# A change to a kernel

A Trainium2 kernel in raw Bass. Each change is traced through the code before it is run; then its result is given, and at the end why.

## The inputs

From the reference program:

~~~python
D_MODEL = 1024
BATCH = 1
SEQ = 128
DEPTH = 2
DEC_BATCH = 1
DEC_SEQ = 512
PAST_LEN = 128
GRID_W = 64
N_EVEN = (DEPTH + 1) // 2
N_ODD = DEPTH // 2
EPS = 1e-6
Q_BLOCK = 128
ROPE_BASE = 10000.0
B_HEADS = 8
B_KV_HEADS = 2
B_HEAD_DIM = 64
A_HEADS = 4
A_QK_DIM = 64
A_V_DIM = 128
A_CHUNK = 64
EVEN_IN = B_HEADS * B_HEAD_DIM + 2 * B_KV_HEADS * B_HEAD_DIM + A_HEADS * (2 * A_QK_DIM + 2 * A_V_DIM) + 4 * A_HEADS
EVEN_MIX = B_HEADS * B_HEAD_DIM + A_HEADS * A_V_DIM
C_HEADS = 8
C_Q_LORA = 384
C_KV_LORA = 256
C_NOPE = 64
C_ROPE = 32
C_V = 64
D_RNN = 512
RG_BLOCKS = 8
RG_BW = D_RNN // RG_BLOCKS
RG_C = 8.0
CONV_W = 4
CONV_LEFT = 2
ODD_IN = C_Q_LORA + C_KV_LORA + C_ROPE + 2 * D_RNN
ODD_MIX = C_HEADS * C_V + D_RNN
N_EXPERTS = 16
EXPERT_FF = 512
EC_CAPACITY = 2
kernel_name = 'hybrid_diffusion_prefix_step'
~~~

The reference program's inputs, by name, type and shape:

~~~text
x_prompt: float32 [1, 128, 1024]
x_sample: float32 [1, 512, 1024]
state_mlstm_C: float32 [1, 1, 2, 4, 64, 128]
state_mlstm_n: float32 [1, 1, 2, 4, 64]
state_mlstm_m: float32 [1, 1, 2, 4]
cache_gqa_k: float32 [1, 1, 128, 2, 64]
cache_gqa_v: float32 [1, 1, 128, 2, 64]
cache_mla_ckv: float32 [1, 1, 128, 256]
cache_mla_krope: float32 [1, 1, 128, 32]
state_rglru_h: float32 [1, 1, 2, 512]
c: float32 [1, 1024]
c_ctx: float32 [1024]
norm1_w: float32 [2, 1024]
norm2_w: float32 [2, 1024]
final_norm_w: float32 [1024]
ada_w: float32 [2, 1024, 6144]
ada_b: float32 [2, 6144]
ev_w_in: float32 [1, 1024, 2320]
ev_w_out: float32 [1, 1024, 1024]
gqa_q_norm: float32 [1, 64]
gqa_k_norm: float32 [1, 64]
mlstm_gate_b: float32 [1, 16]
mlstm_norm_w: float32 [1, 512]
od_w_in: float32 [1, 1024, 1696]
od_w_out: float32 [1, 1024, 1024]
mla_q_norm: float32 [1, 384]
mla_kv_norm: float32 [1, 256]
mla_w_uq: float32 [1, 384, 768]
mla_w_ukv: float32 [1, 256, 1024]
rg_conv_w: float32 [1, 4, 512]
rg_conv_b: float32 [1, 512]
rg_wa: float32 [1, 2, 8, 64, 64]
rg_ba: float32 [1, 2, 512]
rg_wx: float32 [1, 2, 8, 64, 64]
rg_bx: float32 [1, 2, 512]
rg_lambda: float32 [1, 2, 512]
router_w: float32 [2, 1024, 16]
exp_w_gate: float32 [2, 16, 1024, 512]
exp_w_up: float32 [2, 16, 1024, 512]
exp_w_down: float32 [2, 16, 512, 1024]
~~~

## The kernel

This version passes the check below. Parts that the changes do not touch are left out, as marked.

~~~python
import itertools
import math
from contextlib import ExitStack
import concourse.bass as bass
from concourse import mybir
F32 = mybir.dt.float32
F32R = mybir.dt.float32r
U32 = mybir.dt.uint32
I32 = mybir.dt.int32
BF16 = mybir.dt.bfloat16
ALU = mybir.AluOpType
ACT = mybir.ActivationFunctionType
AX = mybir.AxisListType
P = 128
D = 1024
KD = D // P
NS, NP = 512, 128
NT = NS + NP
TILES = NT // P
ST = NS // P
PT = ST
# ... lines 22 to 37 left out
NE, FF = 16, 512
CAPS, CAPP = NS * 2 // NE, NP * 2 // NE
CAP = CAPS + CAPP
# ... lines 41 to 50 left out
    def link(self, ins):
        self(ins)
        self.wait()
class Carve:
    def __init__(self, ap, at=0):
        self.ap, self.at = ap, at
# ... lines 57 to 68 left out
def build(nc, A, O):
    ctx = ExitStack()
    with ctx:
        place = {}
        def sb(name, shape, dt=F32):
# ... lines 74 to 94 left out
        xr = sb("xr", [P, TILES, D])
        proj = sb("proj", [P, TILES, PROJ_W])
        ident = sb("ident", [P, P])
        small = sb("small", [P, 640])
        hold = sb("hold", [P, 2, D])
        psum = ctx.enter_context(nc.psum_tensor("psum", [P, 8, 512], F32))
        def bank(n, w=512):
            return psum[:, n, 0:w]
        def keep_busy(pe, n, b):
            for _ in range(n):
                pe.matmul(bank(b, P), ident[:, :], ident[:, :], start=True, stop=True)
# ... lines 106 to 118 left out
        xm = sb("xm", [P, 2, D])
# ... lines 120 to 164 left out
        one = R4(1)
# ... lines 166 to 198 left out
        def values_of(t, lo=0, n=AH):
            return proj[:, t, C_VA + 129 * lo:C_VA + 129 * (lo + n)].rearrange("p (h e) -> p h e", e=AV + 1)
        def front():
# ... lines 202 to 214 left out
            ROWS = 5 * KD
            MODT = (7, 0, 1, 6)
            ssq, rstd = small[:, 0:TILES], small[:, 8:8 + TILES]
# ... lines 218 to 262 left out
            with nc.Block("front") as block:
# ... lines 264 to 332 left out
                def _(pe):
# ... lines 334 to 378 left out
                    def gate(step):
# ... lines 380 to 445 left out
                def _(act):
# ... lines 447 to 476 left out
                    def gate(step):
# ... lines 478 to 499 left out
                    for what, n in plan:
# ... lines 501 to 507 left out
                        elif what == "apply":
# ... lines 509 to 513 left out
                            for k in range(4, KD):
                                ins = act.activation(xm[:, n % 2, k * P:(k + 1) * P], bank(5 + 2 * (n % 2))[:, (k - 4) * P:(k - 3) * P], ACT.Identity,
                                                     scale=modcol[:, 1, k, c:c + 1], bias=modcol[:, 0, k, c:c + 1])
# ... lines 517 to 537 left out
                def _(dve):
                    own = Steps(dve, s["own"])
# ... lines 540 to 561 left out
                    def weights_low(i):
                        raw, high, low = weights[i][0:3]
                        for k in range(0, KD, 2):
                            dve.wait_ge(s["whigh"], 4 * i + k // 2 + 1)
                            dve.tensor_tensor(low[:, k:k + 2, :], raw[:, k:k + 2, :], high[:, k:k + 2, :], ALU.subtract).then_inc(s["wlow"], 1)
# ... lines 567 to 580 left out
                            dve.tensor_scalar(proj[:, t, C_KA:C_KA + 256], src[:, 0:256], AQ ** -0.5, None, ALU.mult).then_inc(s["half"], 1)
                            ins = dve.tensor_copy(values_of(t, 0, 2)[:, :, 0:AV], src[:, 256:512].rearrange("p (h e) -> p h e", e=AV))
                        ins.then_inc(s["dve"], 1)
                    def gate(step):
# ... lines 585 to 616 left out
                            dve.sem_inc(s["S"], 1)
# ... lines 618 to 714 left out
                            dve.sem_inc(s["rows"], 1)
# ... lines 716 to 737 left out
        def mlstm():
# ... lines 739 to 742 left out
            E = s2(2, 2, 4, P)
# ... lines 744 to 756 left out
            sums = steps[:-2] + [(0, ST), (1, ST)]
# ... lines 758 to 763 left out
            with nc.Block("mlstm") as block:
# ... lines 765 to 878 left out
                def _(act):
                    def exponent(i, d):
                        t = order[i]
                        act.wait_ge(s["mask"], 2 * i + d + 1)
                        if i >= 2:
                            act.wait_ge(s["out"], 2 * (i - 2) + d + 1)
                        for n in range(4):
                            r, j = n // 2, n % 2
                            ex = act.activation(E[:, i % 2, d, n, :], psum[:, 2 + d, n * P:(n + 1) * P], ACT.Exp, bias=col(0, d, t, 2 * j + r))
                        ex.then_inc(s["E"], 1)
# ... lines 889 to 925 left out
                def _(dve):
                    own = Steps(dve, s["own"])
# ... lines 928 to 989 left out
                    last = TILES - 1
# ... lines 991 to 1021 left out
        def attention(name, heads, scale, q_of, k_of, v_of, slots, tmp, extra=None, short=0):
            s = {n: sem(f"{name}_{n}") for n in ("s", "max", "p", "sum", "n", "na", "t", "c0", "c1", "o", "out", "own", "halves")}
            extra = extra or {}
            NB = 5
            four = tmp(4, NT)
            Pb = [four[:, n, :] for n in range(4)] + [xm[:, 1, 0:NT]]
            mx, nb, rsum, rr = (small[:, 300 + 8 * i:300 + 8 * i + NB] for i in range(4))
# ... lines 1029 to 1032 left out
            HALF = NT // 2
# ... lines 1034 to 1038 left out
            def rows(u):
# ... lines 1040 to 1050 left out
            with nc.Block(name) as block:
# ... lines 1052 to 1105 left out
                def _(dve):
                    if "vector" in extra:
                        extra["vector"](dve)
                    own = Steps(dve, s["own"])
                    def take(pair):
# ... lines 1111 to 1144 left out
                def _(act):
                    if "scalar" in extra:
                        extra["scalar"](act)
                    for i in range(N + NB - 1):
# ... lines 1149 to 1161 left out
                        if 1 <= i <= N and by_act(i - 1):
                            u = i - 1
                            act.wait_ge(s["sum"], u + 1)
                            act.activation(Pb[u % NB], Pb[u % NB], ACT.Copy, scale=rr[:, u % NB:u % NB + 1]).then_inc(s["na"], 1)
# ... lines 1166 to 1184 left out
        idx = sb("idx", [CAP, NE], I32)
        gate = sb("gate", [CAP, NE])
# ... lines 1187 to 1190 left out
        def out_splits(l, s):
# ... lines 1192 to 1195 left out
            def vector_end(dve):
                for n, k in enumerate(SPLIT_FIRST[l]):
                    dve.wait_ge(s["high"], n + 1)
                    dve.tensor_tensor(wv_low[:, k, :], wv[:, k, :], wv_high[:, k, :], ALU.subtract).then_inc(s["low"], 1)
            return {"scalar_end": scalar_end, "vector_end": vector_end}
        def out_loads(l, w_out, s):
            def issue(sp, scored):
                sp.dma_start(wv, w_out.rearrange("(k p) n -> p k n", p=P)).then_inc(s["w"], 16)
                if l == 0:
                    for cond in range(2):
                        sp.dma_start(hold[:, cond, :], mod_rows[l, cond:cond + 1, 2 * D:3 * D].to_broadcast([P, D])).then_inc(s["gm"], 16)
                for t in range(TILES):
                    if l == 0:
                        sp.wait_ge(scored, TILES * (((t + 1) * D - 1) // NT + 1))
# ... lines 1210 to 1213 left out
                    sp.dma_start(xr[:, t, :], src).then_inc(s["x"], 16)
                if l:
                    for cond in range(2):
                        sp.dma_start(hold[:, cond, :], mod_rows[l, cond:cond + 1, 2 * D:3 * D].to_broadcast([P, D])).then_inc(s["gm"], 16)
# ... lines 1218 to 1224 left out
        NSLOT, NHIGH, HW = 8, 6, 2048
        SLOT_AT = (4, 5, 2, 3, 0, 1, 6, 7)
        span_of = {n: place[n] for n in ("ring", "xT", "xr")}
        assert span_of["xT"] == span_of["ring"] + 4 * 6 * 4096 and span_of["xr"] == span_of["xT"] + 4 * KD * NT
        wraw = [nc.alloc_sbuf_tensor_at(f"wraw{i}", [P, 4096], F32, offset=place["ring"] + 4 * 4096 * SLOT_AT[i]) for i in range(NSLOT)]
        wlow = [nc.alloc_sbuf_tensor_at(f"wlow{i}", [P, 4096], F32R, offset=place["ring"] + 4 * 4096 * SLOT_AT[i]) for i in range(NSLOT)]
        def load_weights(sp, l, m, ready):
            n, e = EXPERT_ORDER[m]
            src = A[EXPERT_W[n]][l, e].rearrange("(p k) n -> p (k n)", p=P)
            sp.dma_start(wraw[m % NSLOT][:, :], src).then_inc(ready[m % NSLOT], 16)
        def expert_semaphores(l):
            return [sem(f"x{l}_w{i}") for i in range(NSLOT)]
        def out_and_route(l, early, ready):
            s = {n: sem(f"o{l}_{n}") for n in ("mods", "mm", "gx", "x", "sq", "root", "own", "xm", "turned", "copied",
                                              "lg", "mx", "ex", "pt", "pown", "recip", "aff", "affT", "top", "it", "st", "row0", "row1", "stp", "rowp",
                                              "whigh", "wlow", "xhigh", "xlow", "mrow", "rwm", "shifted")}
            cs = Carve(projf)
            mods, nw = cs(2, 2, D), cs(D)
            junk = cs(D)
# ... lines 1244 to 1261 stand in the diff
                @block.sync
                def _(sp):
                    for j in range(2):
                        for cond in range(2):
                            at = KD * (2 * j + cond)
                            sp.dma_start(mrows[at:at + KD, :], mod_rows[l, cond, (4 - j) * D:(5 - j) * D].rearrange("(k p) -> k p", p=P)).then_inc(s["mrow"], 16)
                    sp.dma_start(mrows[4 * KD:5 * KD, :], A["norm2_w"][l].rearrange("(k p) -> k p", p=P)).then_inc(s["mrow"], 16)
                    for cond in range(2):
                        for j in range(2):
                            sp.dma_start(mods[:, cond, j, :], mod_rows[l, cond:cond + 1, (3 + j) * D:(4 + j) * D].to_broadcast([P, D])).then_inc(s["mods"], 16)
                    sp.dma_start(nw, A["norm2_w"][l:l + 1, :].to_broadcast([P, D])).then_inc(s["mods"], 16)
                    with nc.allow_non_contiguous_dma(reason="64-byte rows"):
                        sp.dma_start(rw, A["router_w"][l].rearrange("(k p) e -> p k e", p=P)).then_inc(s["mods"], 16)
# ... lines 1275 to 1280 left out
                    sp.dma_start(shift_v.rearrange("p c e -> p (c e)"), shift_rows[l:l + 1].rearrange("a c e -> a (c e)").to_broadcast([P, 2 * NE])).then_inc(s["mrow"], 16)
                    for t in range(ST):
                        sp.wait_ge(s["x"], 2 * (t + 1))
                        sp.dma_start(x_rows[t * P:(t + 1) * P, :], xr[:, t, :]).then_inc(s["st"], 16)
# ... lines 1285 to 1291 stand in the diff
                    sp.wait_ge(s["row1"], 16 * 2)
                    sp.wait_ge(s["stp"], 16)
                    sp.wait_ge(s["rowp"], 16)
                @block.tensor
                def _(pe):
                    def product(t, h, lo=0, hi=KD):
                        u = 2 * t + h
                        if lo == 0 and u >= 4:
                            pe.wait_ge(s["gx"], u - 3)
                        if lo == 0 and h == 0:
                            pe.wait_ge(s["xlow"], t + 1)
                        for at in range(lo, hi):
# ... lines 1304 to 1315 left out
                    def turn(t):
                        pe.wait_ge(s["x"], 2 * (t + 1))
                        for h in range(2):
                            if t >= 1:
                                pe.wait_ge(s["copied"], 2 * (t - 1) + h + 1)
                            for k in range(4):
                                mm = pe.transpose(bank(4 + h)[:, k * P:(k + 1) * P], xr[:, t, (4 * h + k) * P:(4 * h + k + 1) * P], ident[:, :])
                            mm.then_inc(s["turned"], 1)
                    def logits(t):
                        pe.wait_ge(s["copied"], 2 * t + 2)
                        dst = lg[0][:, t * NE:(t + 1) * NE] if t < ST else lg[1]
                        for k in range(KD):
                            mm = pe.matmul(dst, xT[:, k, t * P:(t + 1) * P], rwm[:, t // ST, k, :], start=(k == 0), stop=(k == KD - 1))
                        mm.then_inc(s["lg"], 1)
                    def turn_modulation():
                        pe.wait_ge(s["mrow"], 16 * 5)
                        pe.transpose(bank(6)[:, 0:5 * KD], mrows[0:5 * KD, :], ident[0:5 * KD, 0:5 * KD]).then_inc(s["shifted"], 1)
                    def shift_logits():
                        pe.wait_ge(s["rwm"], 1)
                        shift = mcol[:, 2 * KD:4 * KD].rearrange("p (c k) -> p c k", c=2)
                        for k in range(KD):
                            mm = pe.matmul(bank(6)[0:NE, 64:66], rw[:, k, :], shift[:, :, k], start=(k == 0), stop=(k == KD - 1))
# ... lines 1338 to 1350 stand in the diff
                        if t == 1:
                            shift_logits()
                        if t:
                            logits(t - 1)
                    product(PT, 0, 0, 3)
                    turn(ST - 1)
                    product(PT, 0, 3, 6)
                    logits(ST - 1)
                    product(PT, 0, 6, KD)
# ... lines 1360 to 1374 stand in the diff
                    def residual(t, h):
                        u = 2 * t + h
                        dve.wait_ge(s["mm"], u + 1)
                        dve.tensor_tensor(g, bank(u % 4), hold[:, t // ST, h * 512:(h + 1) * 512], ALU.mult).then_inc(s["gx"], 1)
                        dve.wait_ge(s["gx"], u + 1)
                        dve.tensor_tensor(xr[:, t, h * 512:(h + 1) * 512], xr[:, t, h * 512:(h + 1) * 512], g, ALU.add).then_inc(s["x"], 1)
                        dve.wait_ge(s["x"], u + 1)
                    def norm(t):
                        dve.wait_ge(s["root"], t + 1)
                        own.link(dve.reciprocal(rstd[:, t:t + 1], rstd[:, t:t + 1]))
                        if t >= 2:
                            dve.wait_ge(s[f"row{t % 2}"], 16 * (t // 2))
                        own.link(dve.scalar_tensor_tensor(out=xm[:, t % 2, :], in0=xr[:, t, :], scalar=rstd[:, t:t + 1], in1=mods[:, t // ST, 1, :],
# ... lines 1388 to 1425 stand in the diff
                        dve.tensor_tensor(wv_low[:, k, :], wv[:, k, :], wv_high[:, k, :], ALU.subtract).then_inc(s["wlow"], 1)
                    rows_low(1)
                    dve.wait_ge(early["gm"], 32)
                    dve.wait_ge(early["x"], 16 * TILES)
                    for t in range(ST):
                        residual(t, 0)
                        if 1 <= t < PT:
                            rows_low(t + 1)
                        residual(t, 1)
                        if t == 0:
                            dve.wait_ge(s["mods"], 16 * 6)
                            for cond in range(2):
                                own(dve.scalar_tensor_tensor(out=mods[:, cond, 1, :], in0=mods[:, cond, 1, :], scalar=1.0, in1=nw, op0=ALU.add, op1=ALU.mult))
                            dve.wait_ge(s["shifted"], 1)
                            own.link(dve.tensor_copy(mcol, bank(6)[:, 0:5 * KD]))
                            for cond in range(2):
                                m8 = mcol[:, KD * cond:KD * (cond + 1)]
                                own.link(dve.scalar_tensor_tensor(out=m8, in0=m8, scalar=1.0, in1=mcol[:, 4 * KD:5 * KD], op0=ALU.add, op1=ALU.mult))
                                ins = dve.tensor_tensor(rwm[:, cond], rw, m8.unsqueeze(2).to_broadcast([P, KD, NE]), ALU.mult)
                            ins.then_inc(s["rwm"], 1)
                        norm(t)
                        if t == 1:
                            dve.wait_ge(s["shifted"], 2)
                            dve.tensor_copy(shift_t[0:NE, :], bank(6)[0:NE, 64:66]).then_inc(s["rwm"], 1)
# ... lines 1450 to 1488 stand in the diff
                    def root(t):
                        act.wait_ge(s["x"], 2 * (t + 1))
                        act.activation(junk, xr[:, t, :], ACT.Square, accum_out=ssq[:, t:t + 1]).then_inc(s["sq"], 1)
                        act.wait_ge(s["sq"], t + 1)
                        act.activation(rstd[:, t:t + 1], ssq[:, t:t + 1], ACT.Sqrt, scale=1.0 / D, bias=EPS).then_inc(s["root"], 1)
                    def turn_copy(t):
                        for h in range(2):
                            act.wait_ge(s["turned"], 2 * t + h + 1)
                            if h == 0:
                                act.wait_ge(s["mm"], 2 * t + 2)
# ... lines 1499 to 1505 stand in the diff
                        act.activation(xh[:, t % 2], xT[:, :, t * P:(t + 1) * P], ACT.Copy).then_inc(s["xhigh"], 1)
                    rows_high(0)
                    for k in split_later:
                        act.activation(wv_high[:, k, :], wv[:, k, :], ACT.Copy).then_inc(s["whigh"], 1)
                    rows_high(1)
                    for t in range(TILES):
                        if 1 <= t < PT:
                            rows_high(t + 1)
                        if t:
                            turn_copy(t - 1)
# ... lines 1516 to 1535 stand in the diff
        pick_last, y_high, y_low = ring_r[:, 5120:5760], ring_r[:, 6408:7432], ring_r[:, 2560:3584]
        def last_result(pe, t, b):
            for h in range(2):
                part = slice(h * 512, (h + 1) * 512)
                pe.matmul(bank(b + h), pick_last[0:CAP, t * P:(t + 1) * P], y_high[0:CAP, part], start=True, stop=False)
                mm = pe.matmul(bank(b + h), pick_last[0:CAP, t * P:(t + 1) * P], y_low[0:CAP, part], start=False, stop=True)
            return mm
        def experts(l, ready, following, x_in):
            s = {n: sem(f"x{l}_{n}") for n in ("g2", "gat0", "gat1", "xT", "xH", "xL", "hs", "hid", "hT", "hH", "hL",
                                              "ys", "ye", "sc", "high", "low", "half", "mm", "ids", "idf", "lasthigh", "last")}
            M = len(EXPERT_ORDER)
            cs = Carve(projf)
            g2 = cs(D)
            xg = cs(2, D)
            hid = cs(FF)
            cr = Carve(proj_r, cs.at)
            xgT = cr(2, KD, CAP)
            high = [cr(HW) for _ in range(2)]
            high += [hold_r, xm_r, xr_r[:, TILES * D - HW:]]
# ... lines 1555 to 1559 left out
            def raw_of(m, h):
                return wraw[m % NSLOT][:, h * HW:(h + 1) * HW]
            def low_of(m, h):
                return wlow[m % NSLOT][:, h * HW:(h + 1) * HW]
            with nc.Block(f"experts_{l}") as block:
                @block.sync
# ... lines 1566 to 1572 stand in the diff
                    if following:
                        following["sync_first"](sp)
                    for m in range(NSLOT, M):
                        sp.wait_ge(s["mm"], m - NSLOT + 1)
# ... lines 1577 to 1580 left out
                    sp.dma_start(ids[0:CAP, :], A["token_ids"].to_broadcast([CAP, NT])).then_inc(s["ids"], 16)
                    sp.wait_ge(s["mm"], M)
                    sp.wait_ge(s["sc"], 16 * (NE - 1))
                    for t in range(TILES):
                        sp.dma_start(xr[:, t, :], x_rows[t * P:(t + 1) * P, :]).then_inc(x_in[t], 16)
                @block.gpsimd
                def _(pool):
                    def gather(e):
                        if e >= 2:
                            pool.wait_ge(s["xT"], 2 * (e - 1))
                        pool.indirect_dma_start(xg[0:CAP, e % 2, :], None, xm_rows,
                                                bass.IndirectOffsetOnAxis(ap=idx[:, e:e + 1], axis=0)).then_inc(s[f"gat{e % 2}"], 16)
                    def scatter(e):
                        pool.wait_ge(s["ys"], 2 * (e + 1))
                        if e == 0:
                            pool.wait_ge(s["g2"], 32)
                        pool.tensor_tensor(ye[0:CAP, :], ye[0:CAP, :], g2[0:CAP, :], ALU.mult).then_inc(s["ye"], 1)
# ... lines 1598 to 1609 left out
                def _(pe):
# ... lines 1611 to 1623 left out
                    def into_hidden(e, n):
# ... lines 1625 to 1631 left out
                        for h in range(2):
# ... lines 1633 to 1635 left out
                            if h == 0:
                                mm.then_inc(s["half"], 1)
# ... lines 1638 to 1645 left out
                    def down(e):
# ... lines 1647 to 1650 left out
                        for h in range(2):
# ... lines 1652 to 1655 left out
                            if h == 0:
                                mm.then_inc(s["half"], 1)
# ... lines 1658 to 1675 left out
                def _(act):
                    def weights_high(m):
                        act.wait_ge(ready[m % NSLOT], 16 * (m // NSLOT + 1))
                        for h in range(2):
                            if m >= 3:
                                act.wait_ge(s["mm"] if h else s["half"], m - 2)
                            act.activation(high_of(m, h), raw_of(m, h), ACT.Copy).then_inc(s["high"], 1)
                    def turn_high(e):
                        if e:
                            act.wait_ge(s["mm"], PLACE_OF[1, e - 1] + 1)
                        for h in range(2):
                            act.wait_ge(s["xT"], 2 * e + h + 1)
                            act.activation(xgT[:, 0, 4 * h:4 * h + 4, :], bank(h)[:, 0:4 * CAP].rearrange("p (k c) -> p k c", k=4), ACT.Copy).then_inc(s["xH"], 1)
                    def gate_hidden(e):
# ... lines 1690 to 1692 left out
                        act.activation(hid[0:CAP, :], bank(2)[0:CAP, :], ACT.Silu).then_inc(s["hs"], 1)
                    def hidden_high(e):
# ... lines 1695 to 1697 left out
                        act.activation(hidT[:, 0], bank(6)[:, 0:FB * CAP].rearrange("p (k c) -> p k c", k=FB), ACT.Copy).then_inc(s["hH"], 1)
                    def weigh(e):
# ... lines 1700 to 1702 left out
                        for c in range(2):
                            act.activation(ye[0:CAP, c * 512:(c + 1) * 512], bank(4 + c)[0:CAP, :], ACT.Copy, scale=gate[:, e:e + 1]).then_inc(s["ys"], 1)
# ... lines 1705 to 1723 left out
                        following["scalar_last"](act, s["mm"])
                    for c in range(2):
                        part = slice(c * 512, (c + 1) * 512)
                        act.wait_ge(s["last"], c + 1)
# ... lines 1728 to 1735 stand in the diff
                        for h in range(2):
                            dve.wait_ge(s["xH"], 2 * e + h + 1)
                            dve.tensor_tensor(xgT[:, 1, 4 * h:4 * h + 4, :], bank(h)[:, 0:4 * CAP].rearrange("p (k c) -> p k c", k=4),
                                              xgT[:, 0, 4 * h:4 * h + 4, :], ALU.subtract).then_inc(s["xL"], 1)
                    def hidden_low(e):
                        dve.wait_ge(s["hH"], e + 1)
                        dve.tensor_tensor(hidT[:, 1], bank(6)[:, 0:FB * CAP].rearrange("p (k c) -> p k c", k=FB), hidT[:, 0], ALU.subtract).then_inc(s["hL"], 1)
                    def hidden(e):
# ... lines 1744 to 1751 stand in the diff
                            weights_low(PLACE_OF[2, e - 1])
                            hidden_low(e - 1)
                        if e + 1 < NE:
                            weights_low(PLACE_OF[0, e + 1])
                        hidden(e)
                        if e + 1 < NE:
                            turn_low(e + 1)
                            weights_low(PLACE_OF[1, e + 1])
                    weights_low(PLACE_OF[2, NE - 1])
                    hidden_low(NE - 1)
                    dve.tensor_copy(idf[0:CAP, :], idx[:, NE - 1:NE]).then_inc(s["idf"], 1)
                    dve.wait_ge(s["ids"], 16)
                    dve.wait_ge(s["idf"], 1)
                    dve.tensor_scalar(pick_last[0:CAP, :], ids[0:CAP, :], idf[0:CAP, :], None, ALU.is_equal)
# ... lines 1766 to 1768 left out
                    dve.wait_ge(s["g2"], 32)
                    for c in range(2):
                        part = slice(c * 512, (c + 1) * 512)
                        dve.scalar_tensor_tensor(out=y_last[0:CAP, part], in0=bank(4 + c)[0:CAP, :], scalar=gate[:, NE - 1:NE], in1=g2[0:CAP, part],
                                                 op0=ALU.mult, op1=ALU.mult).then_inc(s["last"], 1)
# ... lines 1774 to 1803 left out
        v2 = [ringf[:, 8192 + 512 * n:8704 + 512 * n] for n in range(TILES)] + [xmf[:, 512:1024]]
# ... lines 1805 to 1810 left out
        ROWS = [("rg_conv_w", 16), ("rg_conv_b", 4), ("rg_ba", 8), ("rg_bx", 8), ("rg_lambda", 8), ("state_rglru_h", 8)]
# ... lines 1812 to 1836 left out
        def odd_ahead():
            s = {n: sem("n1a_" + n) for n in ("rows", "turnrows", "par", "own", "whigh", "w0", "w1", "w2")}
            def sync_first(sp):
                for cond in range(2):
                    sp.dma_start(prow[2 * KD * cond:2 * KD * (cond + 1), :], mod_rows[1, cond, 0:2 * D].rearrange("(k p) -> k p", p=P)).then_inc(s["rows"], 16)
                sp.dma_start(prow[4 * KD:5 * KD, :], A["norm1_w"][1].rearrange("(k p) -> k p", p=P)).then_inc(s["rows"], 16)
# ... lines 1843 to 1860 left out
            def vector_before(dve):
                own = Steps(dve, s["own"])
# ... lines 1863 to 1865 left out
                for c in range(2):
                    scale = par[:, 2 * KD * c + KD:2 * KD * (c + 1)]
                    own(dve.scalar_tensor_tensor(out=scale, in0=scale, scalar=1.0, in1=par[:, 4 * KD:5 * KD], op0=ALU.add, op1=ALU.mult))
                raw, highs, lo = odd_w[1][0:3]
# ... lines 1870 to 1874 left out
        def odd_front(x_in):
# ... lines 1876 to 1879 left out
            ssq, rstd = small[:, 0:TILES], small[:, 8:8 + TILES]
# ... lines 1881 to 1889 left out
            XSPANS = ((0, 3 * P), (3 * P, 2 * P))
# ... lines 1891 to 1928 left out
            with nc.Block("odd_front") as block:
# ... lines 1930 to 1962 left out
                def _(pe):
# ... lines 1964 to 1973 left out
                    def unit(n):
# ... lines 1975 to 1977 left out
                        if what[0] == "x":
                            lo, width = XSPANS[span]
# ... lines 1980 to 2047 left out
                    def keys_values(n):
# ... lines 2049 to 2055 left out
                        for k in range(2):
                            if n < 8:
                                j, c = n // 2, n % 2
                                lo, w = (0, 512) if c == 0 else (512, 256)
# ... lines 2060 to 2094 left out
                def _(act):
# ... lines 2096 to 2112 left out
                    def evict(n):
# ... lines 2114 to 2117 left out
                        lo, width = XSPANS[span]
# ... lines 2119 to 2162 left out
                    def keys_values(n):
                        act.wait_ge(s["kvmm"], n + 1)
                        b = n % 4
                        if n < 8:
                            j, c = n // 2, n % 2
                            lo, w = (0, 512) if c == 0 else (512, 256)
# ... lines 2169 to 2174 left out
                    for what, n in plan:
# ... lines 2176 to 2185 left out
                        elif what == "apply":
# ... lines 2187 to 2190 left out
                            for k in range(4, KD):
                                ins = act.activation(xm[:, n % 2, k * P:(k + 1) * P], bank(5 + 2 * (n % 2))[:, (k - 4) * P:(k - 3) * P], ACT.Identity,
                                                     scale=par[:, c + KD + k:c + KD + k + 1], bias=par[:, c + k:c + k + 1])
# ... lines 2194 to 2251 left out
                def _(dve):
                    own = Steps(dve, s["own"])
# ... lines 2254 to 2264 left out
                    def weights_low(i, lo=0, hi=4):
                        raw, highs, low = odd_w[i][0:3]
                        for n, ((a, b), high) in list(enumerate(highs))[lo:hi]:
                            if i >= 2:
                                dve.wait_ge(s["whigh"], SPLIT_AT[i] - 4 + n + 1)
                            dve.tensor_tensor(low[:, a:b, :], raw[:, a:b, :], high, ALU.subtract).then_inc(s["wlow"], 1)
                    def soft():
# ... lines 2272 to 2341 left out
                            dve.tensor_tensor(xr[:, n, :], xr[:, n, :], psum[:, SEL_BANK[n]:SEL_BANK[n] + 2, :].rearrange("p a n -> p (a n)"), ALU.add).then_inc(s["add"], 1)
# ... lines 2343 to 2400 left out
        def final_norm(x_in):
            s = {n: sem("f_" + n) for n in ("w", "sel", "add", "sq", "root", "recip", "y", "out")}
            cs = Carve(projf)
            nw, junk = cs(D), cs(D)
            ssq, rstd = small[:, 0:TILES], small[:, 8:8 + TILES]
# ... lines 2406 to 2433 left out
                        dve.tensor_tensor(xr[:, t, :], xr[:, t, :], psum[:, SEL_BANK[t]:SEL_BANK[t] + 2, :].rearrange("p a n -> p (a n)"), ALU.add).then_inc(s["add"], 1)
# ... lines 2435 to 2526 left out
~~~

## The check

Each version is built for the chip and then run in the instruction-level simulator with its race detector on. The run must end, and the outputs must be finite and agree with the reference within bounds. A version can fail by a data race, a semaphore race, a deadlock, NaN or inf, wrong values, a read of memory that it has not written, or a refusal by the build. The simulator fills memory that was never written with NaN and refuses most reads of bytes that still belong to an earlier tile.

## Change 1, to the kernel above

~~~diff
--- before.py
+++ after.py
@@ -1244,18 +1244,20 @@
             rw = cs(KD, NE)
             g = cs(512)
             g2 = cs(2, 512)
-            affT = cs(NT)
-            vals, idxf = cs(CAP), cs(CAP)
+            HALF, B0 = NS // 2, 32
+            affT, affP = cs(HALF), cs(P)
+            vals, idxf, back = cs(CAP), cs(CAP), cs(2, CAPS)
             iu = cs(CAP).bitcast(U32)
-            soft = cs(TILES, NE)
+            soft_all, soft_p = cs(2, 2 * B0), cs(1, NE)
+            soft_s = soft_all.rearrange("p j (h x) -> p j h x", h=2)[:, :, :, 0:NE]
+            merged = cs(4, NE)
             mrows, mcol = cs(P), cs(5 * KD)
             rwm, shift_t, shift_v = cs(2, KD, NE), cs(2), cs(2, NE)
             xh = Carve(proj_r, cs.at)(2, KD, P)
             table = small[:, 40:44]
             ssq, rstd, mxs, sums = small[:, 0:5], small[:, 8:13], small[:, 16:21], small[:, 24:29]
             lg = (bank(7)[:, 0:ST * NE], bank(2)[:, 0:NE])
-            affb = (psum[0:NE, 6, :], psum[0:NE, 3, 0:P])
-            trunk = (slice(0, ST), slice(PT, TILES))
+            affb = (psum[0:B0 + NE, 6, 0:HALF], psum[0:NE, 3, 0:P])
             split_later = [k for k in range(KD) if k not in SPLIT_FIRST[l]]
             K_ORDER = list(SPLIT_FIRST[l]) + split_later
             with nc.Block(f"out_{l}") as block:
@@ -1285,7 +1287,7 @@
                         sp.wait_ge(s["xm"], t + 1)
                         sp.dma_start(xm_rows[t * P:(t + 1) * P, :], xm[:, t % 2, :]).then_inc(s[f"row{t % 2}"], 16)
                     sp.wait_ge(s["mm"], 2 * TILES)
-                    for m in range(2, 6):
+                    for m in range(2, 4):
                         load_weights(sp, l, m, ready)
                     sp.wait_ge(s["st"], 16 * ST)
                     sp.wait_ge(s["row0"], 16 * 2)
@@ -1338,13 +1340,17 @@
                         mm.then_inc(s["shifted"], 1)
                     def turn_affinities(c):
                         pe.wait_ge(s["aff"], c + 1)
-                        for t in range(trunk[c].start, trunk[c].stop):
-                            mm = pe.transpose(affb[c][:, (t % ST) * P:(t % ST + 1) * P], soft[:, t, :], ident[:, :])
+                        if c == 0:
+                            for j in range(2):
+                                mm = pe.transpose(affb[0][:, j * P:(j + 1) * P], soft_all[:, j, 0:B0 + NE], ident[:, :])
+                        else:
+                            mm = pe.transpose(affb[1], soft_p[:, 0, :], ident[:, :])
                         mm.then_inc(s["affT"], 1)
                     keep_busy(pe, 6, 7)
-                    turn_modulation()
                     for t in range(ST):
                         product(t, 0)
+                        if t == 0:
+                            turn_modulation()
                         if t:
                             turn(t - 1)
                         product(t, 1)
@@ -1360,15 +1366,20 @@
                     product(PT, 1, 0, 1)
                     turn_affinities(0)
                     product(PT, 1, 1, KD)
-                    keep_busy(pe, 7, 3)
+                    keep_busy(pe, 5, 3)
                     turn(PT)
                     logits(PT)
-                    keep_busy(pe, 9, 3)
+                    keep_busy(pe, 10, 3)
                     turn_affinities(1)
-                    keep_busy(pe, 6, 2)
+                    keep_busy(pe, 5, 7)
                     pe.wait_ge(s["top"], 1)
-                    pe.transpose(bank(4)[0:CAP, 0:NE], idxf[0:NE, :], ident[0:NE, 0:NE])
-                    pe.transpose(bank(4)[0:CAP, NE:2 * NE], vals[0:NE, :], ident[0:NE, 0:NE]).then_inc(s["it"], 1)
+                    for n, (a, lo) in enumerate(((idxf[0:NE, 0:CAPS], 0), (back[B0:B0 + NE, 0, :], B0), (vals[0:NE, 0:CAPS], 0), (back[B0:B0 + NE, 1, :], B0))):
+                        mm = pe.transpose(bank(4)[0:CAPS, n * NE:(n + 1) * NE], a, ident[lo:lo + NE, lo:lo + NE])
+                    mm.then_inc(s["it"], 1)
+                    keep_busy(pe, 7, 7)
+                    pe.wait_ge(s["top"], 2)
+                    pe.transpose(bank(5)[0:CAP, 0:NE], idxf[0:NE, :], ident[0:NE, 0:NE])
+                    pe.transpose(bank(5)[0:CAP, NE:2 * NE], vals[0:NE, :], ident[0:NE, 0:NE]).then_inc(s["it"], 1)
                 @block.vector
                 def _(dve):
                     own = Steps(dve, s["own"])
@@ -1388,38 +1399,63 @@
                                                           op0=ALU.mult, op1=ALU.mult))
                         dve.tensor_tensor(xm[:, t % 2, :], xm[:, t % 2, :], mods[:, t // ST, 0, :], ALU.add).then_inc(s["xm"], 1)
                         dve.wait_ge(s["xm"], t + 1)
+                    trunk = ((soft_s, lg[0].rearrange("p (h j e) -> p j h e", h=2, j=2), (2, 2),
+                              rstd[:, 0:ST].rearrange("p (h j) -> p j h", h=2), mxs[:, 0:ST].rearrange("p (h j) -> p j h", h=2), sums[:, 0:ST].rearrange("p (h j) -> p j h", h=2),
+                              shift_v[:, 0:1, :].unsqueeze(1).to_broadcast([P, 2, 2, NE])),
+                             (soft_p, lg[1].rearrange("p (t e) -> p t e", e=NE), (1,),
+                              rstd[:, PT:TILES], mxs[:, PT:TILES], sums[:, PT:TILES], shift_v[:, 1:2, :]))
                     def softmax_start(c):
-                        q, v = trunk[c], lg[c].rearrange("p (t e) -> p t e", e=NE)
-                        dve.wait_ge(s["lg"], q.stop)
+                        soft, v, shape, scale, top, _, shift = trunk[c]
+                        full = [P, *shape, NE]
+                        dve.wait_ge(s["lg"], (ST, TILES)[c])
                         if c == 0:
                             dve.wait_ge(s["mrow"], 16 * 7)
-                        own.link(dve.tensor_tensor(soft[:, q], v, rstd[:, q].unsqueeze(2).to_broadcast([P, q.stop - q.start, NE]), ALU.mult))
-                        own.link(dve.tensor_tensor(soft[:, q], soft[:, q], shift_v[:, c:c + 1, :].to_broadcast([P, q.stop - q.start, NE]), ALU.add))
-                        own.link(dve.tensor_reduce(mxs[:, q], soft[:, q], AX.X, ALU.max))
-                        dve.tensor_tensor(soft[:, q], soft[:, q], mxs[:, q].unsqueeze(2).to_broadcast([P, q.stop - q.start, NE]), ALU.subtract).then_inc(s["mx"], 1)
+                        own.link(dve.tensor_tensor(soft, v, scale.unsqueeze(1 + len(shape)).to_broadcast(full), ALU.mult))
+                        own.link(dve.tensor_tensor(soft, soft, shift, ALU.add))
+                        own.link(dve.tensor_reduce(top, soft, AX.X, ALU.max))
+                        dve.tensor_tensor(soft, soft, top.unsqueeze(1 + len(shape)).to_broadcast(full), ALU.subtract).then_inc(s["mx"], 1)
                     def softmax_end(c):
-                        q = trunk[c]
+                        soft, _, shape, _, _, total, _ = trunk[c]
                         dve.wait_ge(s["ex"], c + 1)
-                        own.link(dve.tensor_reduce(sums[:, q], soft[:, q], AX.X, ALU.add))
-                        own.link(dve.reciprocal(sums[:, q], sums[:, q]))
-                        dve.tensor_tensor(soft[:, q], soft[:, q], sums[:, q].unsqueeze(2).to_broadcast([P, q.stop - q.start, NE]), ALU.mult).then_inc(s["aff"], 1)
-                    LO, AT, ROUNDS = (0, NS), (0, CAPS), (CAPS // 8, CAPP // 8)
+                        own.link(dve.tensor_reduce(total, soft, AX.X, ALU.add))
+                        own.link(dve.reciprocal(total, total))
+                        dve.tensor_tensor(soft, soft, total.unsqueeze(1 + len(shape)).to_broadcast([P, *shape, NE]), ALU.mult).then_inc(s["aff"], 1)
+                    ROWS, AT, ROUNDS = (B0 + NE, NE), (0, CAPS), (CAPS // 8, CAPP // 8)
+                    aff = (affT[0:B0 + NE, :], affP[0:NE, :])
                     def take_affinities(c):
                         dve.wait_ge(s["affT"], c + 1)
-                        own.link(dve.tensor_copy(affT[0:NE, LO[c]:(LO + (NT,))[c + 1]], affb[c]))
+                        own.link(dve.tensor_copy(aff[c], affb[c]))
                     def choose(c, lo, hi):
-                        a = affT[0:NE, LO[c]:(LO + (NT,))[c + 1]]
+                        a, rows = aff[c], ROWS[c]
                         for r in range(lo, hi):
                             at = AT[c] + 8 * r
-                            v8 = vals[0:NE, at:at + 8]
+                            v8 = vals[0:rows, at:at + 8]
                             own.link(dve.max(v8, a))
-                            own.link(dve.max_index(iu[0:NE, at:at + 8], v8, a))
+                            own.link(dve.max_index(iu[0:rows, at:at + 8], v8, a))
                             if r + 1 < ROUNDS[c]:
                                 own.link(dve.match_replace(a, v8, a, -1.0))
+                    def offer_main():
+                        second = slice(B0, B0 + NE)
+                        own(dve.tensor_copy(idxf[0:NE, 0:CAPS], iu[0:NE, 0:CAPS]))
+                        own(dve.tensor_scalar(back[second, 0, :], iu[second, CAPS - 1::-1], float(HALF), None, ALU.add))
+                        own.link(dve.tensor_copy(back[second, 1, :], vals[second, CAPS - 1::-1]))
+                        dve.sem_inc(s["top"], 1)
+                    def merge():
+                        dve.wait_ge(s["it"], 1)
+                        first, second, v_first, v_second = [bank(4)[0:CAPS, n * NE:(n + 1) * NE] for n in range(4)]
+                        i_second, v2, take, d = [merged[0:CAPS, n, :] for n in range(4)]
+                        own(dve.tensor_copy(i_second, second))
+                        own.link(dve.tensor_copy(v2, v_second))
+                        own(dve.tensor_tensor(take, v_first, v2, ALU.is_ge))
+                        own(dve.tensor_tensor(gate[0:CAPS, :], v_first, v2, ALU.max))
+                        own.link(dve.tensor_tensor(d, first, i_second, ALU.subtract))
+                        own.link(dve.tensor_tensor(d, d, take, ALU.mult))
+                        own(dve.tensor_tensor(idx[0:CAPS, :], d, i_second, ALU.add))
                     def rows_low(t):
                         dve.wait_ge(s["xhigh"], t + 1)
                         dve.tensor_tensor(xT_r.rearrange("p (k n) -> p k n", k=KD)[:, :, t * P:(t + 1) * P], xT[:, :, t * P:(t + 1) * P], xh[:, t % 2],
                                           ALU.subtract).then_inc(s["xlow"], 1)
+                    own(dve.memset(soft_all, 0.0))
                     rows_low(0)
                     for n, k in enumerate(split_later):
                         dve.wait_ge(s["whigh"], n + 1)
@@ -1450,39 +1486,45 @@
                     softmax_start(0)
                     softmax_end(0)
                     take_affinities(0)
-                    choose(0, 0, 6)
+                    choose(0, 0, 3)
+                    dve.wait_ge(s["mm"], 2 * TILES)
+                    last = slice(512, D)
+                    own.link(dve.tensor_tensor(g, bank((2 * TILES - 1) % 4), hold[:, 1, last], ALU.mult))
+                    dve.tensor_tensor(xr[:, PT, last], xr[:, PT, last], g, ALU.add).then_inc(s["x"], 1)
+                    choose(0, 3, 6)
                     dve.wait_ge(s["root"], PT + 1)
                     dve.reciprocal(rstd[:, PT:TILES], rstd[:, PT:TILES]).then_inc(s["recip"], 1)
                     dve.wait_ge(s["recip"], 1)
+                    softmax_start(1)
                     choose(0, 6, 7)
-                    softmax_start(1)
+                    softmax_end(1)
                     choose(0, 7, ROUNDS[0])
-                    softmax_end(1)
+                    offer_main()
                     take_affinities(1)
                     choose(1, 0, ROUNDS[1])
-                    own.link(dve.tensor_copy(idxf[0:NE, :], iu[0:NE, :]))
-                    own.link(dve.tensor_scalar(idxf[0:NE, CAPS:CAP], idxf[0:NE, CAPS:CAP], float(NS), None, ALU.add))
+                    own.link(dve.tensor_scalar(idxf[0:NE, CAPS:CAP], iu[0:NE, CAPS:CAP], float(NS), None, ALU.add))
                     dve.sem_inc(s["top"], 1)
-                    dve.wait_ge(s["it"], 1)
-                    own(dve.tensor_copy(idx[:, :], bank(4)[0:CAP, 0:NE]))
-                    own(dve.tensor_copy(gate[:, :], bank(4)[0:CAP, NE:2 * NE]))
+                    merge()
+                    dve.wait_ge(s["it"], 2)
+                    own(dve.tensor_copy(idx[CAPS:CAP, :], bank(5)[CAPS:CAP, 0:NE]))
+                    own(dve.tensor_copy(gate[CAPS:CAP, :], bank(5)[CAPS:CAP, NE:2 * NE]))
                 @block.gpsimd
                 def _(pool):
                     own = Steps(pool, s["pown"])
                     pool.wait_ge(early["gm"], 32)
                     pool.wait_ge(early["x"], 16 * TILES)
                     pool.wait_ge(s["mods"], 16 * 6)
-                    for h in range(2):
-                        half = slice(h * 512, (h + 1) * 512)
-                        pool.wait_ge(s["pt"], h + 1)
-                        own.link(pool.tensor_tensor(g2[:, h, :], g2[:, h, :], hold[:, 1, half], ALU.mult))
-                        own.link(pool.tensor_tensor(xr[:, PT, half], xr[:, PT, half], g2[:, h, :], ALU.add))
-                        pool.sem_inc(s["x"], 1)
-                        if h == 0:
-                            pool.wait_ge(s["xm"], ST)
-                            pool.wait_ge(s[f"row{PT % 2}"], 16 * (PT // 2))
-                        own(pool.tensor_tensor(xm[:, PT % 2, half], xr[:, PT, half], mods[:, 1, 1, half], ALU.mult))
-                    pool.wait_ge(s["pt"], 3)
+                    lo, hi = slice(0, 512), slice(512, D)
+                    pool.wait_ge(s["pt"], 1)
+                    own.link(pool.tensor_tensor(g2[:, 0, :], g2[:, 0, :], hold[:, 1, lo], ALU.mult))
+                    own.link(pool.tensor_tensor(xr[:, PT, lo], xr[:, PT, lo], g2[:, 0, :], ALU.add))
+                    pool.sem_inc(s["x"], 1)
+                    pool.wait_ge(s["xm"], ST)
+                    pool.wait_ge(s[f"row{PT % 2}"], 16 * (PT // 2))
+                    own(pool.tensor_tensor(xm[:, PT % 2, lo], xr[:, PT, lo], mods[:, 1, 1, lo], ALU.mult))
+                    pool.wait_ge(s["x"], 2 * TILES)
+                    own(pool.tensor_tensor(xm[:, PT % 2, hi], xr[:, PT, hi], mods[:, 1, 1, hi], ALU.mult))
+                    pool.wait_ge(s["pt"], 2)
                     pool.tensor_tensor(xm[:, PT % 2, :], xm[:, PT % 2, :], mods[:, 1, 0, :], ALU.add).then_inc(s["xm"], 1)
                 @block.scalar
                 def _(act):
@@ -1499,7 +1541,7 @@
                             act.activation(xT[:, 4 * h:4 * h + 4, t * P:(t + 1) * P], bank(4 + h).rearrange("p (k c) -> p k c", k=4), ACT.Copy).then_inc(s["copied"], 1)
                     def exponent(c):
                         act.wait_ge(s["mx"], c + 1)
-                        act.activation(soft[:, trunk[c]], soft[:, trunk[c]], ACT.Exp).then_inc(s["ex"], 1)
+                        act.activation((soft_s, soft_p)[c], (soft_s, soft_p)[c], ACT.Exp).then_inc(s["ex"], 1)
                     def rows_high(t):
                         if t >= 2:
                             act.wait_ge(s["mm"], 2 * (t - 1))
@@ -1516,20 +1558,18 @@
                         if t < PT:
                             root(t)
                     act.activation(table[:, 0:1], ident[:, 0:1], ACT.Exp)
-                    for h in range(2):
-                        act.wait_ge(s["mm"], 2 * PT + h + 1)
-                        act.activation(g2[:, h, :], bank((2 * PT + h) % 4), ACT.Copy).then_inc(s["pt"], 1)
-                        if h == 0:
-                            exponent(0)
-                            act.activation(table[:, 1:2], ident[:, 0:1], ACT.Sqrt)
+                    act.wait_ge(s["mm"], 2 * PT + 1)
+                    act.activation(g2[:, 0, :], bank((2 * PT) % 4), ACT.Copy).then_inc(s["pt"], 1)
+                    exponent(0)
+                    act.activation(table[:, 1:2], ident[:, 0:1], ACT.Sqrt)
+                    turn_copy(PT)
                     root(PT)
                     act.dma_start(x_rows[PT * P:(PT + 1) * P, :], xr[:, PT, :]).then_inc(s["stp"], 16)
-                    turn_copy(PT)
                     act.activation(table[:, 2:3], ident[:, 0:1], ACT.Exp)
-                    act.wait_ge(s["pown"], 6)
+                    exponent(1)
+                    act.wait_ge(s["pown"], 4)
                     act.wait_ge(s["recip"], 1)
                     act.activation(xm[:, PT % 2, :], xm[:, PT % 2, :], ACT.Copy, scale=rstd[:, PT:TILES]).then_inc(s["pt"], 1)
-                    exponent(1)
                     act.wait_ge(s["xm"], TILES)
                     act.dma_start(xm_rows[PT * P:(PT + 1) * P, :], xm[:, PT % 2, :]).then_inc(s["rowp"], 16)
         y_last, ids, idf = ringf[:, 4096:5120], ringf[:, 5760:6400], ringf[:, 6400:6401]
@@ -1566,7 +1606,7 @@
                 def _(sp):
                     for n in range(2):
                         sp.wait_ge(s[f"gat{n}"], 16)
-                    for m in range(6, NSLOT):
+                    for m in range(4, NSLOT):
                         load_weights(sp, l, m, ready)
                     for cond, lo, hi in ((0, 0, CAPS), (1, CAPS, CAP)):
                         sp.dma_start(g2[lo:hi, :], mod_rows[l, cond:cond + 1, 5 * D:6 * D].to_broadcast([hi - lo, D])).then_inc(s["g2"], 16)
@@ -1728,8 +1768,8 @@
                         act.activation(y_high[0:CAP, part], y_last[0:CAP, part], ACT.Copy).then_inc(s["lasthigh"], 1)
                 @block.vector
                 def _(dve):
-                    def weights_low(m):
-                        for h in range(2):
+                    def weights_low(m, lo=0, hi=2):
+                        for h in range(lo, hi):
                             dve.wait_ge(s["high"], 2 * m + h + 1)
                             dve.tensor_tensor(low_of(m, h), raw_of(m, h), high_of(m, h), ALU.subtract).then_inc(s["low"], 1)
                     def turn_low(e):
@@ -1744,8 +1784,9 @@
                         dve.wait_ge(s["hs"], e + 1)
                         dve.wait_ge(s["mm"], PLACE_OF[1, e] + 1)
                         dve.tensor_tensor(hid[0:CAP, :], hid[0:CAP, :], bank(3)[0:CAP, :], ALU.mult).then_inc(s["hid"], 1)
-                    weights_low(0)
+                    weights_low(0, 0, 1)
                     turn_low(0)
+                    weights_low(0, 1, 2)
                     weights_low(1)
                     for e in range(NE):
                         if e:
~~~

### Trace

1. Hunks in order.
- Carve: `affT` becomes 256 wide; new `affP`, `back`, `soft_all` (2×64), `soft_p`, `merged`; `affb[0]` is bank 6, partitions 0:48.
- SP: `load_weights` 2..3 here, 4..7 in `experts`.
- PE: `turn_affinities`, `turn_modulation` moved, `keep_busy` now on bank 7, transposes into banks 4 and 5, "it" counts to 2.
- DVE: softmax views, `offer_main`, `merge`, memset, the second-half residual of tile PT (`g`, bank 1, "x").
- Pool: half loop unrolled, "pown" and "pt" counts change.
- ACT: `turn_copy(PT)` before `root(PT)`, `exponent(1)` earlier.
- Experts DVE: `weights_low(0)` split around `turn_low(0)`.

2. Layout. HALF=256, CAPS=64, CAP=80. `lg[0]` "(h j e)" gives tile t=2h+j; `rstd` "(h j)" agrees. `soft_all[:, j, 0:48]` transposes to rows 0:16 (h=0) and 32:48 (h=1), columns j·128+p. Row e covers tokens 0..255, row 32+e covers 256..511, hence `float(HALF)`. Columns 16:32 are written by `dve.memset(soft_all, 0.0)`, so rows 16:32 of `affT` are zeros. The memset increments "own", and the links of t=0 wait on the raised count before `softmax_start(0)`. Rows 16:32 of `vals` and `iu` are written by `max`/`max_index` and read by no transpose.

3. Merge arithmetic. Eight rounds give each half its top 64 in descending order. `back` reverses the second list. The elementwise max of a descending and an ascending list yields the top 64 of the union. `d*take + i_second` picks the matching index, exact in fp32 below 640. Every `merge` instruction has at most one PSUM input: `v_first` or `first`. All tensors there start at partition 0.

4. Operands of `offer_main`. Input and output both start at partition 32. The step −1 counts elements along the partition. The PE transposes take `back[32:48]` with `ident[32:48, 32:48]`: both operands start at 32, output at partition 0, so the tile position is (32,0), which the Trainium skill, "TensorE: Matmul & The Clock Gate", allows. The final copies start at partition 64.

5. The four transposes into bank 4. Row positions run 0, 32, 0, 32, K=16, each writing `bank(4)[0:64, n*16:(n+1)*16]`. Only the last carries `then_inc(s["it"], 1)`, and no wait stands between them. Can different row tiles write one bank at once? The Trainium skill, "PSUM — Partial Sum Buffer", states that different row tiles may not access the same bank at the same time, that software must synchronise them, and that two such writes to one bank × quadrant raise the collision error at four or more fp32 columns. Here each has 16 columns on quadrants 0 and 1 of bank 4. No printed line separates n=0 from n=1, n=1 from n=2, or n=2 from n=3. This is a PSUM bank conflict on every schedule.

6. "x" now comes from three sites. DVE `residual` gives 1..8, Pool gives one after the low half, DVE one after the high half. Which is ninth? Pool waits "pt"≥1 (mm≥9); DVE waits mm≥10 and `choose(0,0,3)`; nothing printed orders them. The waits are 2(t+1) and u+1≤8, then 10, which needs both. Could Pool's increment fill a count ≤8? Pool needs mm≥9, and `product(PT, 0, 6, KD)` follows `turn(ST-1)`, which waited x≥8. Closed by `pe.wait_ge(s["x"], 2 * (t + 1))`.

7. New DVE residual. It reads bank (10−1)%4=1 after mm≥10. `g` was last read by `residual(3,1)`, waited by x≥8 on DVE. The next DVE lines (`choose`) touch neither. PE, Pool and ACT read `xr[:, PT]` behind x≥10: `turn(PT)`, `pool.wait_ge(s["x"], 2 * TILES)`, `root(PT)`. The store follows `root(PT)`'s waits.

8. "pown" and "pt". Pool increments: two links, two `own` = 4, matching `act.wait_ge(s["pown"], 4)`. "pt": `g2` copy 1, scaled `xm` 2; Pool's last add waits 2. The "xm"≥ST and "row0"≥32 waits survive the unrolling.

9. Deadlock walk. ACT: copy, `exponent(0)`, `turn_copy(4)` (turned≥9,10), `root(4)`, `exponent(1)`. PE: `turn_affinities(0)` needs aff≥1, from `exponent(0)`, which precedes; `product(PT,1)` gives mm=10; DVE `take_affinities(0)`, three rounds, x=10; `turn(4)`, copied=10, `logits(4)`, lg=5. DVE root≥5, recip, `softmax_start(1)`, mx=2, ex=2, aff=2, top=1. PE `turn_affinities(1)`, top≥1, it=1; DVE top=2, `merge`, it=2. ACT needs pown 4 and recip, both reachable. No cycle.

10. `keep_busy` on bank 7. `lg[0]` there was read by the first link of `softmax_start(0)`, before aff=1, which PE waited. `keep_busy(pe, 10, 3)` precedes `affb[1]` on PE, and the next ones leave bank 3 alone while DVE copies it.

11. Banks 4, 5, 6 reuse. Banks 4 and 5 were last read by `turn_copy(4)`; `logits(PT)` waited copied≥10. DVE `merge` reads bank 4 while PE writes bank 5: separate banks. Bank 6 is overwritten by `affb[0]` after aff≥1; the `shift_t` copy precedes, and its completion passes through "rwm", a DMA and mrow≥112 by lines 1275–1280, left out.

12. `idxf` and `vals` while PE reads columns 0:64. DVE writes `vals[0:16, 64:80]` and `idxf[0:16, 64:80]`, disjoint bytes. The bank 5 transposes wait top≥2, raised after a link. `offer_main`: `own`, `own`, `link`, then `sem_inc`; the class head is left out, the link waits the running count. `gate[0:64]` and `gate[64:80]` are disjoint.

13. `turn_modulation` after `product(0,0)` waits mrow≥80; the sixth "mrow" increment depends on `shift_logits`, later on PE. DVE needs shifted≥1 only after `residual(0,1)`. No cycle.

14. `exponent(1)` and `turn_copy(PT)` carry their own waits (mx≥2; turned, mm≥10). `root(PT)` writes `rstd[:, 4]`, while `softmax_start(0)` reads 0:4.

15. Weights. m=4,5 go to SLOT_AT 0,1 after "gat" waits, later than before; `weights_high` waits `ready`. In experts, DVE waits high≥1, xH≥1,2, high≥2. The ACT order and the PE waits on "low" are left out; "low" increments keep their order.

16. Weighing. Counts, layouts and semaphores close on printed lines. The open item is step 5: alternating row tiles writing bank 4 with no wait, certain on every schedule if the race detector models the row-tile rule; the Trainium skill does not say whether it does. A refusal of the reversed or partition-32 operands is possible but unsupported. The forecast is a PSUM bank conflict.

Verdict before the run: it fails with a data race (chance of passing: 42 in 100).

### Result

The version failed with a data race.

~~~text
PsumBankConflict: PSUM bank conflict (core 0): PE WRITE(psum) and the earlier PE WRITE(psum) both use PSUM bank 4, partitions 0-31, and nothing orders them: the earlier instruction is PE instruction #1897 and engine PE is only synchronized with PE instructions through #1880. PSUM collision: two Tensor Engine matmuls from different row tiles (stationary operands at SBUF partitions 0 and 32, tiling mode 32x128) write the same PSUM bank quadrant (partitions 0-63 and 0-63) without ordering. The PE array runs different row tiles of one tiling mode concurrently; on trn2 this is NRT error 1004 (PSUM_COLLISION) at 4 or more fp32 columns per matmul and silently wrong sums at 1-2 columns.
Prior Instruction I-4553 :  PE Matmult wait:S[o0_top]>=1 out=[dt.float32@psum_set+2048:[[4096, 64], [1, 16]]] in=[dt.float32@ident_set:[[128, 16], [1, 16]], dt.float32@proj_set+8272:[[11620, 16], [1, 64]]] start_tensor_calc=True stop_tensor_calc=True is_transpose=True tile_size=(32, 64) tile_position=(0, 0) 
Current Instruction I-4554 :  PE Matmult out=[dt.float32@psum_set+2064:[[4096, 64], [1, 16]]] in=[dt.float32@ident_set+4128:[[128, 16], [1, 16]], dt.float32@proj_set+380192:[[11620, 16], [1, 64]]] start_tensor_calc=True stop_tensor_calc=True is_transpose=True tile_size=(32, 64) tile_position=(32, 0) 
~~~

## Trying a fix

Step 5 found this. I-4553 is `n=0`, row tile 0; I-4554 is `n=1`, `ident[32:48, 32:48]`, row tile 32; both write bank 4. Each row tile needs its own bank. Bank 5 receives the later transposes during `merge`; bank 6 is released by `top`≥1.

~~~diff
--- before.py
+++ after.py
@@ -1375,5 +1375,5 @@
                     pe.wait_ge(s["top"], 1)
                     for n, (a, lo) in enumerate(((idxf[0:NE, 0:CAPS], 0), (back[B0:B0 + NE, 0, :], B0), (vals[0:NE, 0:CAPS], 0), (back[B0:B0 + NE, 1, :], B0))):
-                        mm = pe.transpose(bank(4)[0:CAPS, n * NE:(n + 1) * NE], a, ident[lo:lo + NE, lo:lo + NE])
+                        mm = pe.transpose(bank(4 + 2 * (n % 2))[0:CAPS, n * NE:(n + 1) * NE], a, ident[lo:lo + NE, lo:lo + NE])
                     mm.then_inc(s["it"], 1)
                     keep_busy(pe, 7, 7)
@@ -1443,5 +1443,5 @@
                     def merge():
                         dve.wait_ge(s["it"], 1)
-                        first, second, v_first, v_second = [bank(4)[0:CAPS, n * NE:(n + 1) * NE] for n in range(4)]
+                        first, second, v_first, v_second = [bank(4 + 2 * (n % 2))[0:CAPS, n * NE:(n + 1) * NE] for n in range(4)]
                         i_second, v2, take, d = [merged[0:CAPS, n, :] for n in range(4)]
                         own(dve.tensor_copy(i_second, second))
~~~

Even `n` stays on row tile 0 and bank 4; odd `n` stays on row tile 32 and bank 6, and `merge` follows. `take_affinities(0)` finished reading bank 6 before `top` rose, so its reuse is ordered. No count or space total changes. One `it` increment covers both row tiles, which rests on matmuls completing in order. The remaining risk is a value or race fault that the collision hid. Chance of passing: 82 in 100.

The patched version passed the check.

The pass confirms that separate banks for the two row tiles clear the collision and that the reuse of bank 6 is ordered; no other fault showed. That `take_affinities(0)` has finished reading bank 6 follows from the wait inside `own.link` (the body of `wait` is left out), and also from the printed `dve.wait_ge(s["recip"], 1)`, which DVE passes before it raises `top`. The check also accepts the single `it` increment. The patch cures the fault, not run on a chip, adds no wait and gives up no part of the change. The try's "Each row tile needs its own bank" is stricter than the rule: grouping the transposes by row tile, with a PE wait for the first group's completion before the second, would also order the writes in bank 4 (not run).

## Why change 1 failed

The Trainium skill, "PSUM — Partial Sum Buffer", states the deciding rule: different row tiles of one tiling mode may not write one bank × quadrant unsynchronised. Disjoint columns do not help, nor does queue order.

The earlier kernel also put two transposes into `bank(4)`, but both used `ident[0:NE, 0:NE]`, a single row tile.

On a chip the fault would matter too: that page reports the collision error at these transposes' width (not run on a chip).

The trace in hindsight. Step 5 decided it, with the right bank, row positions and width. Step 3 is false in "one PSUM input: `v_first` or `first`": `second` and `v_second` are PSUM inputs too, which makes four PSUM tensors, still at most one per instruction. Step 1's "`keep_busy` now on bank 7" holds for the two calls around the new transposes; `keep_busy(pe, 5, 3)` and `keep_busy(pe, 10, 3)` stay on bank 3. Step 4's "both start at partition 32" fails for the first instruction of `offer_main`, the copy into `idxf[0:NE, 0:CAPS]`, which starts at partition 0. Step 7 is false for Pool's low half: `xr[:, PT, lo]` is read before `pool.wait_ge(s["x"], 2 * TILES)`, behind Pool's own link, and only the high half is read behind x≥10. None of these bears on the fault. The message settles step 16's doubt: the detector models the row-tile rule. The patched version keeps the reversed and partition-32 operands and passes, so the build accepts them. The trace named no second fault, and the run showed none. Step 11 (bank 6), step 12 (`Steps`), step 13 (the sixth "mrow" increment) and step 15 rested on left-out lines, and so did steps 6 and 9 for the "mm" increments of `product`. Step 16's "close on printed lines" is therefore false.

To carry over. When a change packs small PE transposes or matmuls into one PSUM bank, list each one's operand start partition and tiling mode; those from different row tiles of one tiling mode whose outputs share a quadrant of the bank need separate banks, or a semaphore wait or an explicit drain between them.
